# A change to a kernel

A Trainium2 kernel in Tile. Each change is traced through the code before it is run; then its result is given, and at the end why.

## The inputs

From the reference program:

~~~python
D_MODEL = 1024
BATCH = 1
SEQ = 512
DEPTH = 2
GRID_W = 64
CTX_LEN = 256
N_Q_HEADS = 8
N_KV_HEADS = 2
GQA_GROUP = N_Q_HEADS // N_KV_HEADS
HEAD_DIM = 128
ATTN_WIDTH = N_Q_HEADS * HEAD_DIM
KV_WIDTH = N_KV_HEADS * HEAD_DIM
ROPE_THETA = 10000.0
ROPE_FREQS = HEAD_DIM // 4
Q_BLOCK = 128
ATTN_SCALE = 1.0 / math.sqrt(HEAD_DIM)
GMLP_WIDTH = D_MODEL
GMLP_GROUPS = 4
GMLP_GROUP_DIM = GMLP_WIDTH // GMLP_GROUPS
CHUNK = 128
CONV_WIDTH = D_MODEL
CONV_KERNEL = 31
CONV_PAD = CONV_KERNEL // 2
N_BRANCHES = 3
D_FF = 4 * D_MODEL
EPS = 1e-6
Q_OFF = 0
K_OFF = Q_OFF + ATTN_WIDTH
V_OFF = K_OFF + KV_WIDTH
GU_OFF = V_OFF + KV_WIDTH
GV_OFF = GU_OFF + GMLP_WIDTH
CG_OFF = GV_OFF + GMLP_WIDTH
GATE_OFF = CG_OFF + 2 * CONV_WIDTH
IN_COLS = GATE_OFF + N_BRANCHES * D_MODEL
DEPTH_2 = 1
HEAD_DIM_2 = 64
GDN_HEADS = 6
GDN_CONV = 4
GDN_CHUNK = 64
GDN_WIDTH = GDN_HEADS * HEAD_DIM_2
NSA_HEADS = 6
NSA_KV_HEADS = 2
NSA_GROUP = NSA_HEADS // NSA_KV_HEADS
CMP_LEN = 32
WINDOW = 512
def setup_inputs(seed=0):
    out = dict(first_inputs(seed))
    for name, value in second_inputs(seed + 1).items():
        if name != "x":
            out[name + "_2"] = value
    return out
def setup_inputs(seed=0):
    import zlib
    import numpy as np
    out = dict(_drawn_inputs(seed))
    spreads = {}
    factors = {'ctx': 4.208,
     'q_norm_g': 8.0,
     'k_norm_g': 8.0,
     'conv_b': 7.147,
     'conv_norm_b': 8.0,
     'norm_mix_2': 5.479,
     'gdn_norm_2': 8.0,
     'nsa_q_norm_2': 8.0,
     'nsa_k_norm_2': 8.0,
     'cmp_pos_2': 6.276,
     'norm_ffn_2': 4.411}
    for name, (base, spread) in spreads.items():
        noise = np.random.default_rng([zlib.crc32(name.encode()), seed]).standard_normal(out[name].shape)
        drawn = base * np.exp(spread * noise) if base else spread * noise
        out[name] = __import__('jax').numpy.asarray(drawn.astype(out[name].dtype))
    for name, factor in factors.items():
        out[name] = (out[name] * factor).astype(out[name].dtype)
    return out
~~~

## The kernel

This version passes the check below. Parts that the changes do not touch are left out, as marked.

~~~python
import math
from contextlib import ExitStack
import numpy as np
import concourse.bass as bass
import concourse.tile as tile
from concourse import mybir
F32 = mybir.dt.float32
F32R = mybir.dt.float32r
AF = mybir.ActivationFunctionType
ALU = mybir.AluOpType
AX = mybir.AxisListType.X
PSUM = bass.MemoryType.PSUM
DRAM = bass.MemoryType.DRAM
P = 128
D = 1024
KT = 8
S = 512
NCTX = 256
EPS = 1e-6
CW = 256
Q0, K0, V0, GU0, GV0, CG0, CG1, GA0, GG0, GC0 = (
    0, 1024, 1280, 1536, 2560, 3584, 4608, 5632, 6656, 7680)
PC_MIXPRE, PC_MIXPOST, PC_FFPRE, PC_FFPOST, PC_CB, PC_CNG, PC_CNB, PC_GN = range(0, 64, 8)
# ... lines 24 to 29 left out
class FM:
    def __init__(self, b, n, T, dt, name, new=None):
        self.b, self.n, self.T, self.dt, self.name = b, n, T, dt, name
        self.new = new or b.t
        self.per = S // T
        self.tiles = {}
    def k(self, i):
        t = i // self.per
        if t not in self.tiles:
            self.tiles[t] = self.new(f"{self.name}{t}", self.dt)
        o = (i % self.per) * self.T
        return self.tiles[t][:, o:o + self.T]
class Cols:
    def __init__(self, fm, c0, c1):
        self.fm, self.c0, self.c1, self.T = fm, c0, c1, c1 - c0
    def k(self, i):
        return self.fm.k(i)[:, self.c0:self.c1]
class Tiles:
    def __init__(self, tiles):
        self.tiles, self.T = tiles, S
    def k(self, i):
        return self.tiles[i]
HALVES = ((0, 256), (256, 512))
NB = {"n": 5, "e": 2, "wr": 4, "wh": 4, "wl": 4, "gl": 3, "sm": 32, "t": 51}
class Parts:
    def __init__(self, b, n, T, dt, name, new=None):
        self.T = T
        self.parts = [FM(b, n, 256, dt, f"{name}{i}", new) for i in range(T // 256)]
    def cut(self, c0, c1):
        return [(self.parts[a // 256], a, a + 256) for a in range(c0, c1, 256)]
class Stream:
    def __init__(self, name, T, ctx):
        self.name, self.T, self.nt, self.ctx = name, T, T // P, ctx
        self.halves = HALVES if T == S else ((0, T),)
def advance(g, n=1):
    for _ in range(n):
# ... lines 66 to 68 left out
def interleave(a, b, na, nb):
    la = lb = True
    while la or lb:
        la = la and advance(a, na)
        lb = lb and advance(b, nb)
class Builder:
    def __init__(self, es, tc, I):
# ... lines 76 to 81 stand in the diff
        self.sp = ent(tc.tile_pool(name="sp", bufs=4))
        self.tp = ent(tc.tile_pool(name="tp", bufs=NB["t"]))
        self.dp = ent(tc.tile_pool(name="dp", bufs=1, space=DRAM))
        self.bg = []
        self.bg_rate = 0.0
        self.bg_acc = 0.0
        self.in_bg = False
    def nm(self, name):
        self.uid += 1
        return f"{name}_{self.uid}"
    def fy(self, name, dt=F32):
        return self.xp.tile([P, S], dt, tag="fy", bufs=self.nfy, name=self.nm(name))
    def t(self, name, dt=F32):
        return self.tp.tile([P, S], dt, tag="t", name=self.nm(name))
    def n(self, name, T=S, dt=F32):
        return self.sp.tile([P, S], dt, tag="n", bufs=NB["n"], name=self.nm(name))[:, 0:T]
    def e(self, name, T=S, dt=F32):
        return self.sp.tile([P, S], dt, tag="e", bufs=NB["e"], name=self.nm(name))[:, 0:T]
    def psum(self, name="g"):
        return self.ps.tile([P, 512], F32, tag="g", bufs=4, name=self.nm(name))
    def psum2(self, name="s"):
        if self.ps_y:
            return self.ps.tile([P, 512], F32, tag="y", bufs=4, name=self.nm(name))
        return self.ps.tile([P, 1024], F32, tag="s2", bufs=2, name=self.nm(name))
    def small(self, n, name="sm"):
        return self.sp.tile([P, 24], F32, tag="sm", bufs=NB["sm"], name=self.nm(name))[:, 0:n]
    def tick(self, w=1.0):
        if self.in_bg:
            return
        self.bg_acc += self.bg_rate * w
        while self.bg and self.bg_acc >= 1.0:
            self.bg_acc -= 1.0
            self.run_bg()
    def run_bg(self):
        self.in_bg = True
        self.bg.pop(0)()
        self.in_bg = False
    def flush_bg(self):
        while self.bg:
            self.run_bg()
        self.bg_acc = 0.0
    def keeping(self, load, passes=2, num=KT):
        kept = {}
        def run(number):
            n = NB["wh"] if number < passes - 1 else 0
            ks = list(range(num))[::-1] if number % 2 else list(range(num))
            for i, k in enumerate(ks):
                W = kept.pop(k, None)
                if W is None:
                    W = load(k)
                if i >= num - n:
                    kept[k] = W
# ... lines 134 to 141 stand in the diff
        lo = self.wp.tile([P, KT * P], F32R, tag="wl", bufs=NB["wl"], name=self.nm("wl"))[:, 0:n]
        nc.scalar.copy(hi, raw)
# ... lines 144 to 149 stand in the diff
        raw = self.wp.tile([P, KT * P], F32, tag="wr", bufs=NB["wr"], name=self.nm("wr"))
        nc.sync.dma_start(raw, ap)
        for u in range(2):
            hi, lo = self.t("wth", F32R), self.t("wtl", F32R)
            self.split(raw[:, u * S:(u + 1) * S], hi, lo)
            r += [[w[:, k * P:(k + 1) * P] for w in (hi, lo)] for k in range(4)]
        return r
    def mm3(self, ps, a, b, start, stop):
        mm = self.nc.tensor.matmul
        mm(ps, a[0], b[0], start=start, stop=False)
        mm(ps, a[0], b[1], start=False, stop=False)
        mm(ps, a[1], b[0], start=False, stop=stop)
    def gemm(self, ps, W, act, n=P, ks=range(KT), first=0, last=KT - 1):
# ... lines 163 to 172 stand in the diff
        for k in range(KT):
            self.mm3(ps, [x.k(k)[:, j * P:(j + 1) * P] for x in act], W[k], k == 0, k == KT - 1)
    def split(self, src, hi, lo):
        self.nc.scalar.copy(hi, src)
        self.nc.vector.tensor_sub(lo, src, hi.bitcast(F32))
    def colsum(self, acc, T, ps=None):
        ps = self.psum2("cs") if ps is None else ps
        for j in range(T // P):
            self.nc.tensor.matmul(ps[:, j:j + 1], acc[:, j * P:(j + 1) * P], self.ones, start=True, stop=True)
        return ps[:, :T // P]
    def rsqrt(self, ss, n, scale, post=None, rows=P):
        nc = self.nc
        v = self.small(n)[0:rows]
        nc.vector.tensor_scalar(v, ss, scale, EPS, op0=ALU.mult, op1=ALU.add)
        r = self.small(n)[0:rows]
        nc.gpsimd.tensor_tensor(r, v, self.mhalf[0:rows].to_broadcast([rows, n]), ALU.pow)
        if post is not None:
            r2 = self.small(n)[0:rows]
            nc.vector.tensor_scalar(r2, r, post, None, op0=ALU.mult)
            return r2
        return r
    def bcast(self, col, T, ps=None):
        ps = self.psum2("bc") if ps is None else ps
        for j in range(T // P):
            self.nc.tensor.transpose(ps[:, j * P:(j + 1) * P],
                                     col[:, j:j + 1].to_broadcast([P, P]), self.ident)
        return ps[:, :T]
    def add_sq(self, acc, src, k, tile, eng=None):
        nc = self.nc
        if k == 0:
            nc.scalar.activation(acc, src, AF.Square)
        else:
            sq = tile("sq", acc.shape[1])
            nc.scalar.activation(sq, src, AF.Square)
            (eng or nc.gpsimd).tensor_tensor(acc, acc, sq, ALU.add)
    def row_scale(self, acc, T):
        return self.rsqrt(self.colsum(acc, T), T // P, 1.0 / D)
    def norm_apply(self, x, T, bc, A, B, hi, lo, ks=range(KT)):
        nc = self.nc
        for k in ks:
            u = self.n("u", T)
            nc.vector.tensor_mul(u, x.k(k), bc)
            f = self.n("f", T)
            if B is None:
                nc.scalar.activation(hi.k(k), u, AF.Copy, scale=A[:, k:k + 1])
                nc.gpsimd.tensor_scalar(f, u, A[:, k:k + 1], 1.0, op0=ALU.mult, op1=ALU.mult)
            else:
                nc.scalar.activation(hi.k(k), u, AF.Identity, scale=A[:, k:k + 1], bias=B[:, k:k + 1])
                nc.gpsimd.tensor_scalar(f, u, A[:, k:k + 1], B[:, k:k + 1], op0=ALU.mult, op1=ALU.add)
            nc.vector.tensor_tensor(lo.k(k), f, hi.k(k).bitcast(F32), ALU.subtract)
    def new_act(self, T, name, n=KT):
        return [FM(self, n, T, F32R, name + "h"), FM(self, n, T, F32R, name + "l")]
    def load_x(self, dram, T, name):
        x = FM(self, KT, T, F32, name)
        per = S // T
        for k in range(0, KT, per):
            x.k(k)
            self.nc.sync.dma_start(x.tiles[k // per], dram[:, k * T:(k + per) * T])
        return x
    def load_half(self, x, dram, i):
        T = dram.shape[1] // KT
        src = dram.rearrange("p (k t) -> p k t", t=T)
        for k in range(0, KT, 2):
            x.k(k)
            self.nc.sync.dma_start(x.tiles[k // 2].rearrange("p (k t) -> p k t", t=256),
                                   src[:, k:k + 2, i * 256:i * 256 + 256])
    def store_half(self, x, dram, i):
        T = dram.shape[1] // KT
        dst = dram.rearrange("p (k t) -> p k t", t=T)
        for k, t in x.tiles.items():
            self.nc.sync.dma_start(dst[:, 2 * k:2 * k + 2, i * 256:i * 256 + 256],
                                   t.rearrange("p (k t) -> p k t", t=256))
    def store_x(self, x, dram):
        for i, t in x.tiles.items():
            self.nc.sync.dma_start(dram[:, i * S:(i + 1) * S], t)
    def setup(self):
        nc, I = self.nc, self.I
# ... lines 250 to 258 left out
    def setup_layers(self, pool):
        nc, I = self.nc, self.I
# ... lines 261 to 263 left out
        sc = pool.tile([P, 2 * KT], F32, name="scc")
        nc.scalar.activation(sc, self.cc, AF.Silu)
        self.st = pool.tile([P, KT, 32], F32, name="adast")
# ... lines 267 to 269 left out
        for l in range(2):
# ... lines 271 to 273 left out
            self.mod.append(pool.tile([P, 12, 2, 4], F32, name=f"mod{l}"))
    def setup_rope(self):
        nc, I, pool = self.nc, self.I, self.lp
# ... lines 277 to 281 left out
        nc, I, pool = self.nc, self.I, self.xp
# ... lines 283 to 289 left out
    def ada_jobs(self, l, c0, c1):
        nc = self.nc
        jobs = []
# ... lines 293 to 296 left out
            raw = self.wp.tile([P, KT * P], F32, tag="wr", bufs=NB["wr"], name=self.nm("wr"))
# ... lines 298 to 307 left out
        def end(c):
# ... lines 309 to 318 left out
            del v[c]
        for c in range(c0, c1):
            for g in range(4):
                jobs.append(lambda c=c, g=g: chunk(c, g))
                if g == 1 and c > c0:
                    jobs.append(lambda c=c: end(c - 1))
            jobs.append(lambda c=c: row(c))
        return jobs + [lambda: None, lambda: end(c1 - 1)]
    def vec(self, l, i, s):
        return self.mod[l][:, 2 * i:2 * i + 2, s, :]
    def fold(self, l, s, i, pc, plus_one, name):
        nc = self.nc
        r = self.lp.tile([P, KT], F32, tag=f"fold{s}_{i}", bufs=2, name=self.nm(name))
        g = self.pcol[l][:, pc:pc + KT].rearrange("p (a b) -> p a b", b=4)
        nc.vector.scalar_tensor_tensor(r.rearrange("p (a b) -> p a b", b=4), self.vec(l, i, s),
                                       1.0 if plus_one else 0.0, g, op0=ALU.add, op1=ALU.mult)
        return r
    def shift(self, l, s, i, name):
        r = self.lp.tile([P, KT], F32, tag=f"shift{s}_{i}", bufs=2, name=self.nm(name))
# ... lines 338 to 346 stand in the diff
        nc.scalar.activation(a, ps, AF.Copy, scale=g)
        r = self.n("rr", T)
        nc.scalar.activation(r[0:64], ps[64:128], AF.Copy, scale=g[64:128])
        nc.scalar.activation(r[64:128], ps[0:64], AF.Copy, scale=g[0:64])
        nc.vector.tensor_mul(a, a, self.cos[:, t0:t0 + T])
# ... lines 352 to 390 stand in the diff
        W = len(kvs) * 256
        nk = W // P
        vt = [[v.k(j) for v in V] for (K, V) in kvs for j in range(2)]
        qs, work = {}, {}
        def project(hd, part):
            if part == 0:
                qs[hd] = [self.psum("q")[:, :T], self.win(l, Q0 + hd * P)]
                self.gemm(*qs[hd], h, ks=range(0, 4))
                return
            ps, w = qs[hd]
            self.gemm(ps, w, h, ks=range(4, 8))
            sq = self.n("hsq", T)
            nc.scalar.activation(sq, ps, AF.Square)
            if st.ctx:
                a = self.n("qa", T)
                nc.scalar.activation(a, ps, AF.Copy, scale=g)
            else:
                a = self.rope(ps, T, 0, g)
            q = [self.t("qh", F32R)[:, :T], self.t("ql", F32R)[:, :T]]
            self.split(a, *q)
            qs[hd] = [q, sq]
        def stats(hd):
            q, sq = qs[hd]
            ss = self.colsum(sq, T, self.psum("cs"))
            qs[hd] = [q, self.rsqrt(ss, st.nt, 1.0 / P, post=1.0 / math.sqrt(P))]
# ... lines 416 to 448 left out
        def values(hd, qp):
            PT = work.pop((hd, qp))
            kv = hd // 4
# ... lines 452 to 461 left out
        for t in range(first, n + lv):
# ... lines 463 to 465 left out
            if nqp == 2:
                if 0 <= hd < 8:
                    project(hd, part)
                if part == 0 and 0 <= hd - 1 < 8:
                    stats(hd - 1)
            else:
                if 0 <= hd < 8:
                    project(hd, 0)
                    project(hd, 1)
                if 0 <= hd - 1 < 8:
                    stats(hd - 1)
            if 0 <= t - lv < n:
                values(*units[t - lv])
            if 0 <= t - lt < n:
# ... lines 480 to 485 stand in the diff
        for k in range(n):
            self.split(x.k(k), r[0].k(k), r[1].k(k))
        return r
    def branch(self, st, l, h, act, wname, gate0, merged, ahead, out=None):
        nc, T = self.nc, st.T
        sg = FM(self, KT, T, F32, "sg")
        def gate(k):
            pg = self.psum("pg")[:, :T]
            self.gemm(pg, self.win(l, gate0 + k * P), h)
            nc.scalar.activation(sg.k(k), pg, AF.Sigmoid)
            self.tick()
        for k in range(ahead):
            gate(k)
# ... lines 499 to 505 stand in the diff
                nc.vector.tensor_mul(sg.k(k), pb, sg.k(k))
                nc.gpsimd.tensor_tensor(merged.k(k), merged.k(k), sg.k(k), ALU.add)
            if out:
                self.split(merged.k(k), out[0].k(k), out[1].k(k))
            self.tick()
            if k + ahead < KT:
                gate(k + ahead)
    def gmlp(self, st, l, h):
        nc, T = self.nc, st.T
        gv = [[self.t("gv") for _ in range(2)] for _ in range(st.nt)]
        ss = [self.small(4) for _ in range(st.nt)]
        for c in range(4):
            W = self.win_tok(l, GV0 + c * CW)
            for j in range(st.nt):
                ps = self.psum("gv")[:, :CW]
                self.gemm_tok(ps, W, h, j)
                o = (c % 2) * CW
                dst = gv[j][c // 2][:, o:o + CW]
                nc.scalar.activation(dst, ps, AF.Gelu_apprx_tanh)
                junk = self.e("junk", CW)
                nc.scalar.activation(junk, dst, AF.Square, accum_out=ss[j][:, c:c + 1])
                self.tick(0.5)
        for j in range(st.nt):
            s1 = self.small(1)
            nc.vector.tensor_reduce(s1, ss[j], AX, ALU.add)
            rs = self.rsqrt(s1, 1, 1.0 / D)
# ... lines 532 to 534 left out
        pend = None
# ... lines 536 to 549 left out
        for k in range(KT):
# ... lines 551 to 556 left out
            pend = (k, u)
        finish(*pend)
        return act
    def conv_jobs(self, st, l, h, Y):
        nc, T = self.nc, st.T
        pc = self.pcol[l]
        jobs = []
# ... lines 564 to 594 left out
    def conv_act_jobs(self, st, l, Y, act):
        nc, T = self.nc, st.T
# ... lines 597 to 606 left out
            nc.vector.tensor_scalar(mu, self.colsum(v["ss"], T), 1.0 / D, None, op0=ALU.mult)
            v["mu"] = mu
        def square():
            bc = self.bcast(v["mu"], T)
# ... lines 611 to 615 left out
        def scale():
            v["rs"] = self.row_scale(v["acc"], T)
        def bcast():
            v["bc"] = self.bcast(v["rs"], T)
        def apply(k):
            nc.vector.tensor_mul(Y.k(k), Y.k(k), v["bc"])
# ... lines 622 to 630 left out
    def acc(self, T, name="acc"):
        return self.sp.tile([P, 256], F32, tag="acc", bufs=4, name=self.nm(name))[:, 0:T]
    def norm_jobs(self, x, T, rs, A, B, hv):
        v = {}
        def step(k):
            if k == 0:
                v["bc"] = self.bcast(rs() if callable(rs) else rs, T)
            self.norm_apply(x, T, v["bc"], A, B, *hv, ks=(k,))
        return [lambda k=k: step(k) for k in range(KT)]
    def chain_jobs(self, y, T, acc, G, x, A, B, hv, done=None):
        nc = self.nc
        v = {}
        def a():
            v["r"] = self.row_scale(acc(), T)
        def b():
            bc = self.bcast(v["r"], T)
            v["acc"] = self.acc(T, "xacc")
            for k in range(KT):
                u = self.n("ru", T)
                nc.vector.tensor_mul(u, y.k(k), bc)
                nc.vector.scalar_tensor_tensor(x.k(k), u, G[:, k:k + 1], x.k(k), op0=ALU.mult, op1=ALU.add)
                self.add_sq(v["acc"], x.k(k), k, self.n, nc.vector if k == KT - 1 else None)
        def c():
            v["r"] = self.row_scale(v["acc"], T)
        def d():
            self.norm_apply(x, T, self.bcast(v["r"], T), A, B, *hv)
            if done:
                done()
        nop = lambda: None
        return [a, b, nop, nop, nop, c, d]
    def spread(self, jobs, units):
# ... lines 662 to 674 stand in the diff
            self.spread(conv, 45.0)
            merged = FM(self, KT, T, F32, "m" + st.name)
            act = self.new_act(T, "os")
            for k in range(KT):
                self.split(O.k(k), act[0].k(k), act[1].k(k))
            del O
            self.branch(st, l, h, lambda: act, "w_attn_o", GA0, merged, 4)
            self.setup_gmlp(l)
            act = self.gmlp(st, l, h)
            self.branch(st, l, h, lambda: act, "w_gmlp_o", GG0, merged, 2)
            self.flush_bg()
        act = self.new_act(T, "c")
        self.spread(self.conv_act_jobs(st, l, Y, act), None)
        self.run_bg()
        out = self.new_act(T, "m" + st.name)
        def rest():
            self.spread(jobs(), 7.0 if st.ctx else None)
            return act
        self.branch(st, l, h, rest, "w_conv_o", GC0, merged, KT, out)
        self.flush_bg()
        return out
    def ff(self, sts, hs, w1, w2, pre, tail, after, jobs=()):
# ... lines 697 to 707 left out
        def up(k, W, si, c0, c1):
            T, q, k = c1 - c0, k // KT, k % KT
            ps = self.psum("f1")[:, :T]
            self.gemm(ps, W, [Cols(x, c0, c1) for x in hs[si]])
            r = self.e("relu", T)
            nc.scalar.activation(r, ps, AF.Relu)
            cut = (lambda x: [(x, c0, c1)]) if q < 3 else (lambda x: x.cut(c0, c1))
            parts = list(zip(*(cut(x) for x in hidden(q)[si])))
            for (hi, a, b), _ in parts:
                o = slice(a, b) if q < 3 else slice(0, 256)
                nc.scalar.activation(hi.k(k)[:, o], r[:, a - c0:b - c0], AF.Square)
            nc.gpsimd.tensor_tensor(r, r, r, ALU.mult)
            for (hi, a, b), (lo, _, _) in parts:
                o = slice(a, b) if q < 3 else slice(0, 256)
                nc.vector.tensor_tensor(lo.k(k)[:, o], r[:, a - c0:b - c0], hi.k(k)[:, o].bitcast(F32), ALU.subtract)
        def down(q, hid, k, W, si, c0, c1, acc=None, first=False):
            T = c1 - c0
            ps = self.psum("f2")[:, :T]
            seg = (lambda x: Cols(x, c0, c1)) if q < 3 else (lambda x: x.parts[c0 // 256])
            if q:
                self.gemm(ps, W, [seg(x) for x in hid[si]])
            else:
                self.gemm(ps, W, [seg(x) for x in hid[si]], ks=range(KT)[::-1], first=KT - 1, last=0)
            for y, a, b in ys[si].cut(c0, c1):
                p = ps[:, a - c0:b - c0]
                if q == 0:
                    nc.scalar.copy(y.k(k), p)
                else:
                    nc.vector.tensor_add(y.k(k), p, y.k(k))
                if acc is not None:
                    self.add_sq(acc, y.k(k), not first, self.e)
# ... lines 739 to 750 stand in the diff
        def last(passes):
            load = self.keeping(lambda k: self.wload(w2(k, 3)), len(passes))
            for n, (si, a, b) in enumerate(passes):
                acc = self.acc(b - a, "facc")
                for i, (k, W) in enumerate(load(n)):
                    down(3, hids[3], k, W, si, a, b, acc, i == 0)
                    self.tick()
                self.spread(tail(si, a, b, ys[si].parts[a // 256], lambda acc=acc: acc), None)
        for q in range(4):
            for si in [list(range(len(sts)))] if q < 3 else [[s] for s in range(len(sts))][::-1]:
                for k in range(KT + extra if q < 2 else q * KT, (q + 1) * KT):
                    W = self.wload(w1(k))
                    for s in si:
                        up(k, W, s, 0, sts[s].T)
                    self.tick()
                if q == 3 and si != [0]:
                    last([(si[0], 0, sts[si[0]].T)])
            if q < 3:
                hid = hids.pop(q)
                for k in range(KT):
                    W = self.wload(w2(k, q))
                    for si, st in enumerate(sts):
                        down(q, hid, k, W, si, 0, st.T)
                    self.tick()
                del hid
        self.flush_bg()
        last([(0, *c) for c in HALVES])
        del hids[3]
        after()
        self.flush_bg()
    def first_block(self):
# ... lines 782 to 792 stand in the diff
            for k in range(KT):
                self.add_sq(acc, x.k(k), k, self.n, nc.vector)
            r = self.row_scale(acc, T)
# ... lines 796 to 857 stand in the diff
                acc = self.acc(256, "wacc")
                for n, (k, W) in enumerate(load(i)):
                    ps = self.psum("wo")[:, :256]
                    self.gemm(ps, W, [Cols(m, c0, c1) for m in mg])
                    nc.scalar.copy(y.k(k), ps)
                    self.add_sq(acc, y.k(k), n, self.e)
                    self.tick()
                pre = self.chain_jobs(y, 256, lambda acc=acc: acc, G1[0], x, A2[0], B2[0],
                                      [Cols(z, c0, c1) for z in h2[0]],
                                      lambda x=x, i=i: self.store_half(x, dst, i))
# ... lines 868 to 873 stand in the diff
                s, i = sts[si].ctx, c0 // 256
                x = FM(self, KT, 256, F32, f"xn{s}{i}")
                if s:
                    self.load_half(x, dram["c1"], 0)
                else:
                    self.load_half(x, dram[f"x{2 * l + 1}"], i)
                if s not in h:
                    h[s] = self.new_act(sts[si].T, "hb" if last else "hn")
                hv = [Cols(z, c0, c1) for z in h[s]]
                if last:
                    return self.chain_jobs(y, T, acc, G2[s], x, self.nm2, None, hv,
                                           lambda: self.store_half(x, dram["x4"], i))
                An, Bn = self.fold(1, s, 1, PC_MIXPRE, True, "A"), self.shift(1, s, 0, "B")
                return self.chain_jobs(y, T, acc, G2[s], x, An, Bn, hv,
                                       None if s else lambda: self.store_half(x, dram["x2"], i))
            def after():
                if last:
                    self.project_pre(h[0])
                    return
# ... lines 893 to 899 stand in the diff
            del h2
            if not last:
                kvs = [kvs[0], kvs[1], kvs["c"]]
        return h[0], dram["x4"]
    def setup2(self):
        nc, I, pool = self.nc, self.I, self.bp
# ... lines 906 to 940 left out
        nc.scalar.activation(y, ps, AF.Copy, scale=col(3))
# ... lines 942 to 951 left out
        for hd in range(2):
# ... lines 953 to 959 left out
    def nsa_q(self, ps, t):
        nc = self.nc
        sq = self.n("nsq")
# ... lines 963 to 970 left out
    def nsa_q_stats(self, t):
        nc = self.nc
        tp = self.psum2("nqt")
        sq = self.nsq.pop(t)
# ... lines 975 to 1039 left out
    def project_pre(self, h):
        I = self.I
# ... lines 1042 to 1045 left out
        for c0, c1 in HALVES:
# ... lines 1047 to 1059 left out
    def project_first(self, h):
        I = self.I
# ... lines 1062 to 1071 left out
        nc, I = self.nc, self.I
# ... lines 1073 to 1095 left out
    def k_tok(self, h):
# ... lines 1097 to 1100 left out
        W = [[w[:, k * n:(k + 1) * n] for w in Wc] for Wc in self.Wk for k in range(Wc[0].shape[1] // n)]
        for j in range(4):
# ... lines 1103 to 1105 left out
            sq = self.e("ksq", CW)
            nc.scalar.activation(sq, ps[:, :CW], AF.Square)
            ss = self.small(4)
# ... lines 1109 to 1112 left out
    def kv_tok(self, h):
# ... lines 1114 to 1116 left out
        W = self.wload_tok(self.I["w_in2t"])
        for j in range(4):
# ... lines 1119 to 1121 left out
            if j % 2:
# ... lines 1123 to 1126 left out
                nc.scalar.activation(self.ksx[:, 32:] if x == 0 else self.kwf, tp, AF.Copy,
                                     scale=self.c["c2"][:, 37 + x:38 + x])
                yield
    def compress(self, i):
# ... lines 1131 to 1135 left out
        for hd in range(2):
# ... lines 1137 to 1145 left out
                raw = self.wp.tile([P, KT * P], F32, tag="wr", bufs=NB["wr"], name=self.nm("cw1"))
# ... lines 1147 to 1155 left out
        tp = self.psum2("hidT")
# ... lines 1157 to 1162 left out
        for hd in range(2):
# ... lines 1164 to 1170 left out
        sq = self.n("csq")[0:31, 0:P]
        nc.scalar.activation(sq, po, AF.Square)
        ss = self.small(2)[0:31]
# ... lines 1174 to 1178 left out
        tp = self.psum2("kcT")[:, 0:31]
        nc.tensor.transpose(tp, kc, self.ident[0:31, 0:31])
        nc.scalar.activation(self.ksx[:, 0:31], tp, AF.Copy, scale=c["c2"][:, 39:40])
    def gdn_prep(self):
# ... lines 1183 to 1189 left out
        def rows(p):
            tps = {}
            for what in "kqv":
# ... lines 1193 to 1201 left out
                sq = self.n("gsq")
                nc.scalar.activation(sq, tp, AF.Square)
                ss = self.small(8)
# ... lines 1205 to 1268 left out
    def gdn_inverse(self):
# ... lines 1270 to 1281 left out
        def mm4(ps, a, b):
            for x in range(4):
                xs = slice(x * P, (x + 1) * P)
# ... lines 1285 to 1361 left out
    def gdn_scan(self):
        nc, c = self.nc, self.c
        h64 = lambda a: a.rearrange("p (a b) -> p a b", b=64)
        bc = lambda a: a.unsqueeze(2).to_broadcast([a.shape[0], a.shape[1], 64])
# ... lines 1366 to 1370 left out
        state = lambda: self.bp.tile([P, 384], F32, tag="S", bufs=3, name=self.nm("S"))
        St = state()
        nc.gpsimd.memset(St, 0.0)
        oT, late = {}, {}
        def out1(j, po):
            o = oT[j] = self.t("oT")[:, 0:384]
            nc.vector.tensor_mul(h64(o), h64(po[:, 0:384]), bc(self.rq[:, j, :]))
            sq = self.n("osq", 384)
            nc.scalar.activation(sq, o, AF.Square)
            ss = self.small(6)
# ... lines 1381 to 1426 left out
    def out2(self, k, src):
        hi, lo = self.t("y2h", F32R), self.t("y2l", F32R)
        self.split(src, hi, lo)
        self.y2[0][k], self.y2[1][k] = hi, lo
    def nsa(self):
# ... lines 1432 to 1437 left out
        def scores(n, i):
# ... lines 1439 to 1445 left out
            if i == 0:
# ... lines 1447 to 1451 left out
                sc, sk, sw = s[:, 0:32], s[:, 32:160], s[:, 160:288]
            else:
# ... lines 1454 to 1457 left out
                sc, sk, sw = s[:, 0:32] if o else None, s[:, o:o + w], s2[:, 0:w]
# ... lines 1459 to 1569 left out
    def second_block(self, h, xin, out):
        nc, I = self.nc, self.I
        sx = Stream("x", S, 0)
        xd = self.dp.tile([P, KT * S], F32, name="x5")
        self.y2 = [{}, {}]
        with self.tc.tile_pool(name="bp", bufs=1) as self.bp:
# ... lines 1576 to 1581 left out
        h2 = self.new_act(S, "h4")
        pre = []
        load = self.keeping(lambda k: self.wload(I["w_out2"][k, 0]))
        for i, (c0, c1) in enumerate(HALVES):
# ... lines 1586 to 1595 left out
            def scale(acc=acc, v=v):
# ... lines 1597 to 1601 left out
            pre = [scale, apply]
# ... lines 1603 to 1614 left out
        with self.tc.tile_pool(name="ff2", bufs=1) as self.xp:
            self.ff([sx], [h2], lambda n: I["w_ff1_2"][n, 0], lambda n, q: I["w_ff2_2"][n, q], pre, tail,
                    lambda: None)
def build(tc, I, out):
    with ExitStack() as es:
        b = Builder(es, tc, I)
        b.setup()
        with tc.tile_pool(name="lp", bufs=1) as lp:
            b.ps_y = False
            with tc.tile_pool(name="ps", bufs=4, space=PSUM) as b.ps:
# ... lines 1625 to 1627 left out
        with tc.tile_pool(name="ps2", bufs=4, space=PSUM) as b.ps:
# ... lines 1629 to 1645 left out
    T, N = x.shape
# ... lines 1647 to 1655 left out
def layout(i):
# ... lines 1657 to 1678 left out
    qkv, z, ba, q, kv, gate, u = np.split(w, [1152, 1536, 1548, 1932, 2700, 2718], axis=1)
# ... lines 1680 to 1707 left out
    same = (a[:, None] // 64) == (a[None] // 64)
# ... lines 1709 to 1712 left out
    sc = (a % 64)[:, None] - np.arange(64)[None]
# ... lines 1714 to 1729 left out
    for g, wd in enumerate((2, 4, 8, 16)):
# ... lines 1731 to 1747 left out
~~~

## The check

Each version is built for the chip and then run in the instruction-level simulator with its race detector on. The run must end, and the outputs must be finite and agree with the reference within bounds. A version can fail by a data race, a semaphore race, a deadlock, NaN or inf, wrong values, a read of memory that it has not written, or a refusal by the build. The simulator fills memory that was never written with NaN and refuses most reads of bytes that still belong to an earlier tile. Tile gives a tile its slot at its first write; tiles of one tag take their slots in the order in which the code first writes them, while other ready work may be reordered; a deadlock over slots is found when the kernel is built.

## Change 1, to the kernel above

~~~diff
--- before.py
+++ after.py
@@ -76,6 +76,7 @@
         self.tc, self.nc, self.I = tc, tc.nc, I
         self.uid = 0
         self.wcount = self.pool_share = 0
+        self.wmode, self.wd = None, {}
         ent = es.enter_context
         self.cp = ent(tc.tile_pool(name="cp", bufs=1))
         self.wp = ent(tc.tile_pool(name="wp", bufs=2))
@@ -134,8 +135,16 @@
                 yield k, W
                 del W
         return run
-    def wload(self, ap, n=KT * P):
+    def wload(self, ap, n=KT * P, key=None):
         nc = self.nc
+        if key and self.wmode == "load":
+            self.wcount += 1
+            r = []
+            for u, tag in enumerate(("wr", "wr") if self.wcount % 3 == 0 else ("wh", "wl")):
+                w = self.wp.tile([P, KT * P], F32R, tag=tag, bufs=NB[tag], name=self.nm(tag))[:, 0:n]
+                nc.sync.dma_start(w.bitcast(F32), self.wd[key][u][:, 0:n])
+                r.append(w)
+            return r
         raw = self.wp.tile([P, KT * P], F32, tag="wr", bufs=NB["wr"], name=self.nm("wr"))[:, 0:n]
         nc.sync.dma_start(raw, ap)
         hi = self.wp.tile([P, KT * P], F32R, tag="wh", bufs=NB["wh"], name=self.nm("wh"))[:, 0:n]
@@ -144,6 +153,10 @@
         self.wcount += 1
         eng = nc.gpsimd if self.pool_share and self.wcount % self.pool_share == 0 else nc.vector
         eng.tensor_tensor(lo, raw, hi.bitcast(F32), ALU.subtract)
+        if key and self.wmode == "store" and key not in self.wd:
+            self.wd[key] = [self.dp.tile([P, KT * P], F32, name=self.nm("wd")) for _ in range(2)]
+            for w, d in zip((hi, lo), self.wd[key]):
+                nc.sync.dma_start(d[:, 0:n], w.bitcast(F32))
         return hi, lo
     def wload_t(self, ap):
         nc, r = self.nc, []
@@ -163,10 +176,10 @@
         for k in ks:
             w = W[k] if len(W) == KT else [w[:, k * n:(k + 1) * n] for w in W]
             self.mm3(ps, w, [x.k(k) for x in act], k == first, k == last)
-    def wload_tok(self, ap):
+    def wload_tok(self, ap, key=None):
         r = []
         for u in range(2):
-            W = self.wload(ap[u])
+            W = self.wload(ap[u], key=key and key + (u,))
             r += [[w[:, k * CW:(k + 1) * CW] for w in W] for k in range(4)]
         return r
     def gemm_tok(self, ps, W, act, j):
@@ -338,9 +351,9 @@
         self.nc.vector.tensor_copy(r.rearrange("p (a b) -> p a b", b=4), self.vec(l, i, s))
         return r
     def win(self, l, c0):
-        return self.wload(self.I["w_in"][l, c0 // P, 0])
+        return self.wload(self.I["w_in"][l, c0 // P, 0], key=("w_in", l, c0))
     def win_tok(self, l, c0):
-        return self.wload_tok(self.I["w_in_t"][l, (c0 - GV0) // CW if c0 >= GV0 else 4])
+        return self.wload_tok(self.I["w_in_t"][l, (c0 - GV0) // CW if c0 >= GV0 else 4], ("w_in_t", l, c0))
     def rope(self, ps, T, t0, g):
         nc = self.nc
         a = self.n("ra", T)
@@ -352,39 +365,50 @@
         nc.gpsimd.tensor_tensor(r, r, self.sin[:, t0:t0 + T], ALU.mult)
         nc.vector.tensor_add(a, a, r)
         return a
-    def kv(self, st, l, h, c0, c1):
-        nc, T = self.nc, c1 - c0
-        hv = [Cols(x, c0, c1) for x in h]
+    def kv(self, l, parts):
+        nc = self.nc
         g = self.pcol[l][:, PC_KN:PC_KN + 1]
-        K, V = self.new_act(T, "k" + st.name, 2), self.new_act(256, "v" + st.name, T // P)
-        pend = []
+        r, pend = [], []
+        hv = [[Cols(x, c0, c1) for x in h] for _, h, c0, c1 in parts]
+        for i, (st, h, c0, c1) in enumerate(parts):
+            T = c1 - c0
+            r.append([(self.new_act(256, "k" + st.name, 2), self.new_act(256, "v" + st.name, 2))
+                      for _ in range(T // 256)])
+        Wk = [None, None]
         for m in range(2):
-            ps = self.psum("k")[:, :T]
-            self.gemm(ps, self.win(l, K0 + m * P), hv)
-            sq = self.n("ksq", T)
-            nc.scalar.activation(sq, ps, AF.Square)
-            if st.ctx:
-                a = self.n("ka", T)
-                nc.scalar.activation(a, ps, AF.Copy, scale=g)
-            else:
-                a = self.rope(ps, T, c0, g)
-            pend.append((a, sq))
-            self.tick()
+            Wk[m] = self.win(l, K0 + m * P)
+            for i, (st, h, c0, c1) in enumerate(parts):
+                T = c1 - c0
+                ps = self.psum("k")[:, :T]
+                self.gemm(ps, Wk[m], hv[i])
+                sq = self.n("ksq", T)
+                nc.scalar.activation(sq, ps, AF.Square)
+                if st.ctx:
+                    a = self.n("ka", T)
+                    nc.scalar.activation(a, ps, AF.Copy, scale=g)
+                else:
+                    a = self.rope(ps, T, c0, g)
+                pend.append((i, m, T, a, sq))
+                self.tick()
         W = self.win_tok(l, V0)
-        for j in range(T // P):
-            ps = self.psum("v")[:, :CW]
-            self.gemm_tok(ps, W, hv, j)
-            self.split(ps, V[0].k(j), V[1].k(j))
-            if j == 0:
-                ss = [self.colsum(sq, T) for _, sq in pend]
-                rs = [self.rsqrt(x, T // P, 1.0 / P) for x in ss]
-            self.tick()
-        for m, (a, sq) in enumerate(pend):
-            bc = self.bcast(rs[m], T)
+        ss = None
+        for i, (st, h, c0, c1) in enumerate(parts):
+            for j in range((c1 - c0) // P):
+                ps = self.psum("v")[:, :CW]
+                self.gemm_tok(ps, W, hv[i], j)
+                V = r[i][j // 2][1]
+                self.split(ps, V[0].k(j % 2), V[1].k(j % 2))
+                if ss is None:
+                    ss = [self.colsum(sq, T) for _, _, T, _, sq in pend]
+                    rs = [self.rsqrt(x, p[2] // P, 1.0 / P) for x, p in zip(ss, pend)]
+                self.tick()
+        for x, (i, m, T, a, sq) in zip(rs, pend):
+            bc = self.bcast(x, T)
             nc.vector.tensor_mul(a, a, bc)
-            self.split(a, K[0].k(m), K[1].k(m))
-        return K, V
-    def attention(self, st, l, h, kvs, fill=()):
+            for u, (K, _) in enumerate(r[i]):
+                self.split(a[:, u * 256:u * 256 + 256], K[0].k(m), K[1].k(m))
+        return [kv for x in r for kv in x]
+    def attention(self, st, l, h, kvs, fill=(), beside=()):
         nc, T, nqp = self.nc, st.T, st.nt // 2
         g = self.pcol[l][:, PC_QN:PC_QN + 1]
         O = FM(self, KT, T, F32, "o" + st.name)
@@ -480,6 +504,10 @@
                 turn(*units[t - lt])
             if t in (-1, 0) and fill:
                 fill.pop(0)()
+            if beside:
+                beside.pop(0)()
+        for j in beside:
+            j()
         return O
     def split_fm(self, x, n, T, name):
         r = self.new_act(T, name, n)
@@ -499,7 +527,7 @@
         act = act()
         for k in range(KT):
             pb = self.psum("pb")[:, :T]
-            self.gemm(pb, self.wload(self.I[wname][l, k, 0]), act)
+            self.gemm(pb, self.wload(self.I[wname][l, k, 0], key=(wname, l, k)), act)
             if wname == "w_attn_o":
                 nc.vector.tensor_mul(merged.k(k), pb, sg.k(k))
             else:
@@ -662,13 +690,13 @@
         self.flush_bg()
         self.bg = list(jobs)
         self.bg_rate = len(self.bg) / units + 1e-6 if units else 1.0
-    def mixer(self, st, l, h, kvs, early=(), jobs=lambda: ()):
+    def mixer(self, st, l, h, kvs, early=(), jobs=lambda: (), beside=()):
         nc, T = self.nc, st.T
         with self.tc.tile_pool(name=f"mx{st.name}{l}", bufs=1) as self.xp:
             Y = FM(self, KT, T, F32, "y" + st.name)
             conv = self.conv_jobs(st, l, h, Y)
             fill, conv = conv[:2], conv[2:]
-            O = self.attention(st, l, h, kvs, fill)
+            O = self.attention(st, l, h, kvs, fill, beside)
             n = len(conv) // (len(early) + 1)
             for i, j in enumerate(early):
                 conv.insert((n + 1) * (i + 1) - 1, j)
@@ -739,12 +767,9 @@
         extra = len(sts) == 1
         self.spread(pre, None)
         load = self.keeping(lambda k: self.wload(w1(k)), num=KT + extra)
-        for n, (c0, c1) in enumerate(HALVES):
+        for n, (si, c0, c1) in enumerate([(0, *c) for c in HALVES] if extra else [(0, 0, S), (1, 0, NCTX)]):
             for k, W in load(n):
-                for si in range(1, len(sts)):
-                    if not n:
-                        up(k, W, si, 0, sts[si].T)
-                up(k, W, 0, c0, c1)
+                up(k, W, si, c0, c1)
                 self.tick()
             if n == 0:
                 self.spread(jobs, 45.0)
@@ -782,11 +807,11 @@
         nc, I = self.nc, self.I
         sx, sc = Stream("x", S, 0), Stream("c", NCTX, 1)
         dram = {n: self.dp.tile([P, KT * (S if n[0] == "x" else NCTX)], F32, name=n)
-                for n in ("x1", "x2", "x3", "x4", "c1", "yc")}
+                for n in ("x1", "x2", "x3", "x4", "c1")}
         jobs = self.ada_jobs(0, 0, 4)
         for j in jobs[:-1]:
             j()
-        ci = self.load_x(I["ctxT"], NCTX, "ci")
+        ci, xi = self.load_x(I["ctxT"], NCTX, "ci"), self.load_x(I["xT"], S, "xi")
         rs = {}
         def stats(s, x, T):
             acc = self.n("acc", T)
@@ -796,62 +821,41 @@
             rs[s] = self.lp.tile([P, T // P], F32, name=f"rs{s}")
             nc.vector.tensor_copy(rs[s], r)
         stats(1, ci, NCTX)
+        stats(0, xi, S)
         jobs[-1]()
         self.setup_rope()
         h, kvs = {}, []
         for l in range(2):
             last = l == 1
-            A = [self.fold(l, s, 1, PC_MIXPRE, True, "A") for s in range(2)]
-            B = [self.shift(l, s, 0, "B") for s in range(2)]
             if not last:
-                h[1] = self.new_act(NCTX, "hc")
+                A = [self.fold(l, s, 1, PC_MIXPRE, True, "A") for s in range(2)]
+                B = [self.shift(l, s, 0, "B") for s in range(2)]
+                h[1], h[0] = self.new_act(NCTX, "hc"), self.new_act(S, "hx")
                 self.norm_apply(ci, NCTX, self.bcast(rs[1], NCTX), A[1], B[1], *h[1])
-                del ci
-                kvc = self.kv(sc, l, h[1], 0, NCTX)
-                self.pool_share = 2
-                xs = {}
-                def more():
-                    xs["x"] = self.load_x(I["xT"], S, "xi")
-                    return [lambda: stats(0, xs["x"], S)]
-                mg = self.mixer(sc, l, h[1], [kvc], jobs=more)
-                xi = xs.pop("x")
-                self.pool_share = 0
-                h[0] = self.new_act(S, "hx")
-                self.spread(self.norm_jobs(xi, S, rs[0], A[0], B[0], h[0]), 7.0)
-                y = FM(self, KT, NCTX, F32, "yc")
-                self.run_bg()
-                for k in range(KT):
-                    ps = self.psum("woc")[:, :NCTX]
-                    self.gemm(ps, self.wload(I["w_out"][l, k, 0]), mg)
-                    nc.scalar.copy(y.k(k), ps)
-                    self.tick()
-                self.flush_bg()
-                self.store_x(y, dram["yc"])
-                del xi, y
-                kvs = [self.kv(sx, l, h[0], *c) for c in HALVES] + [kvc]
+                self.norm_apply(xi, S, self.bcast(rs[0], S), A[0], B[0], *h[0])
+                del ci, xi
+                kvc, = self.kv(l, [(sc, h[1], 0, NCTX)])
+                hd = [self.dp.tile([P, KT * NCTX], F32, name=f"hc{i}") for i in range(2)]
+                for x, d in zip(h.pop(1), hd):
+                    for i, t in x.tiles.items():
+                        nc.sync.dma_start(d[:, i * S:(i + 1) * S], t.bitcast(F32))
+                kvs = self.kv(l, [(sx, h[0], 0, S)]) + [kvc]
+                self.wmode = "store"
             late = {}
             h2, sts = [], [sx]
-            def context():
+            def folds():
                 late["G1"] = [self.fold(l, s, 2, PC_MIXPOST, False, "G1") for s in range(2)]
                 late["A2"] = [self.fold(l, s, 4, PC_FFPRE, True, "A2") for s in range(2)]
                 late["B2"] = [self.shift(l, s, 3, "B2") for s in range(2)]
                 late["G2"] = [self.fold(l, s, 5, PC_FFPOST, False, "G2") for s in range(2)]
-                if last:
-                    return ()
-                y, x = self.load_x(dram["yc"], NCTX, "yc"), self.load_x(I["ctxT"], NCTX, "xc")
-                acc = self.acc(NCTX, "cacc")
-                for k in range(KT):
-                    self.add_sq(acc, y.k(k), k, self.n)
-                h2.append(self.new_act(NCTX, "hc2"))
-                sts.append(sc)
-                return self.chain_jobs(y, NCTX, lambda: acc, late["G1"][1], x, late["A2"][1], late["B2"][1],
-                                       h2[0], lambda: self.store_x(x, dram["c1"]))
-            mg = self.mixer(sx, l, h[0], kvs, self.ada_jobs(0, 4, 12) if not last else (), context)
+                return ()
+            mg = self.mixer(sx, l, h[0], kvs, self.ada_jobs(0, 4, 12) if not last else (), folds)
+            h.pop(0)
             G1, A2, B2, G2 = (late[n] for n in ("G1", "A2", "B2", "G2"))
             h2.insert(0, self.new_act(S, "hx2"))
             src, dst = (I["xT"] if l == 0 else dram["x2"]), dram[f"x{2 * l + 1}"]
             pre = []
-            load = self.keeping(lambda k: self.wload(I["w_out"][l, k, 0]))
+            load = self.keeping(lambda k: self.wload(I["w_out"][l, k, 0], key=("w_out", l, k)))
             for i, (c0, c1) in enumerate(HALVES):
                 x, y = FM(self, KT, 256, F32, f"xm{i}"), FM(self, KT, 256, F32, f"yx{i}")
                 self.load_half(x, src, i)
@@ -868,6 +872,29 @@
                 if i == 0:
                     self.spread(pre, None)
             del x, y, mg
+            if not last:
+                self.wmode = "load"
+                sts.append(sc)
+                h[1] = [FM(self, KT, NCTX, F32R, f"hc{p}") for p in "hl"]
+                for x, d in zip(h[1], hd):
+                    for i in range(4):
+                        x.k(2 * i)
+                        nc.sync.dma_start(x.tiles[i].bitcast(F32), d[:, i * S:(i + 1) * S])
+                self.bg = []
+                mg = self.mixer(sc, l, h[1], [kvc], beside=list(pre))
+                del h[1], kvc
+                x, y = self.load_x(I["ctxT"], NCTX, "xc"), FM(self, KT, NCTX, F32, "yc")
+                acc = self.acc(NCTX, "cacc")
+                for k in range(KT):
+                    ps = self.psum("woc")[:, :NCTX]
+                    self.gemm(ps, self.wload(I["w_out"][l, k, 0], key=("w_out", l, k)), mg)
+                    nc.scalar.copy(y.k(k), ps)
+                    self.add_sq(acc, y.k(k), k, self.e)
+                h2.append(self.new_act(NCTX, "hc2"))
+                pre = self.chain_jobs(y, NCTX, lambda acc=acc: acc, G1[1], x, A2[1], B2[1], h2[1],
+                                      lambda x=x: self.store_x(x, dram["c1"]))
+                del x, y, mg
+                self.wmode = None
             h, kvs, xn = {}, {}, {}
             def tail(si, c0, c1, y, acc):
                 T = c1 - c0
@@ -893,7 +920,7 @@
                 for key, st, c in (("c", sc, (0, NCTX)), (0, sx, HALVES[0]), (1, sx, HALVES[1])):
                     if key == 1:
                         self.flush_bg()
-                    kvs[key] = self.kv(st, 1, h[st.ctx], *c)
+                    kvs[key], = self.kv(1, [(st, h[st.ctx], *c)])
             with self.tc.tile_pool(name=f"ff{l}", bufs=1) as self.xp:
                 self.ff(sts, h2, lambda n: I["w_ff1"][l, n, 0], lambda n, q: I["w_ff2"][l, n, q], pre, tail, after,
                         self.ada_jobs(1, 0, 12) if not last else ())
~~~

### Trace

1. The diff in order.
- `__init__`: adds `wmode=None` and `wd={}`.
- `wload`: gains `key`. Mode "load" DMAs two F32R tiles (tags `wr`,`wr` or `wh`,`wl`) from DRAM; mode "store" writes hi and lo to two new `dp` tiles.
- `wload_tok`, `win`, `win_tok`, `branch`: pass keys.
- `kv`: takes a list of parts, works up to 512 columns, returns one (K,V) per 256 columns.
- `attention`, `mixer`: `beside` jobs, one per turn.
- `ff`: the first passes become (0,0,512),(1,0,256) with two streams.
- `first_block`: context mixer moves after the x mixer; `hc` is spilled to DRAM; `yc` DRAM, `more` and `pool_share = 2` go.

2. Does every "load" key exist? `self.wd[key]` raises KeyError otherwise. "store" is set after both `kv` calls, so the x mixer at l=0 and the `w_out` loop run in it. Attention gives ("w_in",0,hd*128) for hd 0..7, gmlp gives ("w_in_t",0,2560+256c,u), the gates three times 8 columns, and the branches `w_attn_o`, `w_gmlp_o`, `w_conv_o` for k 0..7. The context mixer takes the same code with the same l, so the same keys. `w_out` is stored in the first `keeping` pass, whose `range(num)` covers all 8; pass 2 is stopped by `key not in self.wd`. The convolution's loads are left out; if they use `win`, their columns come from `l` and `k`, since `conv_jobs(st, l, h, Y)` is shared. Calls without a key fall through to the ordinary path. `kv` runs with `wmode` None both at l=0 and in `after`, because `self.wmode = None` follows the context `w_out`.

3. Do the spilled weights share one `dp` slot (bufs=1)? `self.nm("wd")` gives each a distinct name, and `x1`..`c1` are likewise separate by name in one comprehension. Size: about 96 keys times two times 128×1024×4 B, near 100 MB of a 24 GiB memory. Store and load touch the same dp tile, so the read-after-write is Tile's to order. The slice `[:, 0:n]` is 1024 columns on both sides.

4. Are the DMA operands legal? The Trainium skill's DMA page says casts need the GpSimd queue and that a float32r destination always casts. Here `w.bitcast(F32)` makes both sides F32, so `nc.sync` moves raw bits. The bits are those that `nc.scalar.copy(hi, raw)` and the subtraction wrote as F32R, so the context gets identical weights. Whether a builder check wants an F32R matmul operand to be written by an F32R instruction, the Trainium skill does not say; this stays a residual risk.

5. Weight slots in load mode. wcount%3==0 takes two `wr` of 4, else one `wh` and one `wl` of 4. A gmlp token load holds two wloads: one `wr` pair and one `wh`/`wl` pair, or two `wh`/`wl` pairs. Unkeyed `raw` loads also use `wr`, one each, and are done after the split. `gemm` follows its load at once in gates and branches. In the context attention, `project(hd, 0)` and `project(hd, 1)` are adjacent. No more than 4 of a tag are held.

6. `kv` by hand for (sx, 0, 512). r[0] gets two pairs. m=0: psum [P,512], one bank; sq0, a0, rr0 in tag `n`. m=1: sq1, a1, rr1; with rr0 finished, five live against bufs 5, as rr1 ends in `tensor_add`. The first V trip then runs `colsum`, freeing sq0 and sq1. j=0..3: pair j//2 and `k(j % 2)` give (0,0),(0,1),(1,0),(1,1). `rsqrt(x, 4, ...)` fits `small` 24. Then `bcast(x, 512)` fits an s2 tile; u=0,1 split a[:, 0:256] and a[:, 256:512]. The RoPE offset is c0=0, so columns 0..511. Context: one pair, one unpacked by `kvc, =`; `after` passes 256 columns and also unpacks one. The order becomes [half0, half1, kvc], as attention's `len(kvs) * 256` expects.

7. Start of first_block. `stats(0, xi, S)` writes `rs[0]` before its `bcast`. Tag `t` then: ci 4, xi 8, hc 8, hx 16 = 36 of 51. Folds of indices 0 and 1 need `ada_jobs(0, 0, 4)`, ended by `jobs[-1]()`. At l=1, A and B are not formed and nothing later reads them there. Spill of `hc`: four tiles of 512 columns each into [P, 2048]; the reload calls `x.k(2 * i)`, which creates tile i for i=0..3, and DMAs columns i*512. All eight tiles are written before the mixer reads them.

8. `t` slots in the context attention, the deadlock question. Live: h2[0] 16, xm1 4, yx1 4, hc 8, kvc 4, O up to 4, Y up to 4 = 44. The x attention had hx 16, kv 12, O 8, Y 8 = 44 in the same 51, leaving out the `qh`/`ql` tiles and counting Y as full, although the jobs that write Y are spread only after `attention` returns. Probability tiles are left out, but nk is 2 blocks for context against 6 for x. Heads in flight may be more, since each unit is a head; yet O grows only with the units while xm1 and yx1 end with the chain's 7 jobs. Later: 16+8+Y 4+merged 4+act 8+sg 4 = 44. After the mixer: h2 16, mg 8, x 4, y 4, hc2 8 = 40. No shortage appears.

9. Is x's second half complete and ordered? With i=0, `spread(pre, None)` queues 7 jobs at rate 1.0, and the i=1 loop ticks 8 times, so `self.bg = []` drops nothing. The i=1 chain goes in by `list(pre)`: one job per turn, and the loop runs at least 8 turns; `for j in beside` catches leftovers. Its `bcast` takes an s2 slot beside the scores, whose lines are left out; the readers of earlier scores do not need this `bcast`, so they can go ahead. Tag `n` use is short-lived, with one `hsq` held.

10. Does the `ff` read h2 before it is written? h2[0] is full after `beside`. The new `pre` is the context chain writing h2[1], first read in pass n=1. Pass 0 has 8 ticks at rate 1.0 for 7 jobs, and `spread(jobs, 45.0)` flushes at n==0 anyway. `store_x(x, dram["c1"])` precedes the tail's `load_half`. With one stream, `extra` is true and the passes are HALVES as before. `up` at c1-c0=512 uses one bank and one `e` tile of 512.

11. Names: `G1[1]`, `A2[1]`, `B2[1]` come from `late`, set by `folds` in `rest()` after `flush_bg` ran the early ada jobs. `h.pop(0)` follows the mixer's use; `h` is rebuilt by `tail` and `return h[0]` finds it. `del h[1], kvc` happens once, at l=0; l=1 takes kvs from `after`. The removed `pool_share = 2` leaves 0, which picks VectorE.

12. Weighing: no certain fault was found. The riskiest new access is the F32R tile filled by `nc.sync.dma_start(w.bitcast(F32), self.wd[key][u][:, 0:n])`, closed by the matching store under the same key with the same bits. Left over are a refusal over F32R producers and a slot deadlock through unseen attention lines. The forecast is that it will pass.

Verdict before the run: it passes the check (chance of passing: 73 in 100).

### Result

The version deadlocked.

~~~text
DeadlockException: Deadlock detected!
Tile sg2_1182_5560 (needed by I-5561, InstActivation from kernel.py::523) is waiting for a slot of tag 't' of pool 'tp' (bufs=51); all of that tag's slots are held by gh0_1039_4813, gh1_1052_4879, gh2_1064_4936, gh3_1077_4997, gh4_1089_5058, gh5_1116_5198, gh6_1128_5259, gh7_1133_5282, gl0_1040_4814, gl1_1053_4880, gl2_1065_4937, gl3_1078_4998, gl4_1090_5059, gl5_1117_5199, gl6_1129_5260, gl7_1134_5283, hxh0_95_414, hxh1_99_422, hxh2_103_430, hxh3_107_438, hxh4_111_446, hxh5_115_454, hxh6_119_462, hxh7_123_470, hxl0_96_417, hxl1_100_425, hxl2_104_433, hxl3_108_441, hxl4_112_449, hxl5_116_457,  [cut]
Tile adat_1214_5755 (needed by I-5756, InstMatmult from kernel.py::324) is waiting for a slot of tag 'g' of pool 'ps' (bufs=4); all of that tag's slots are held by pb_1200_5668, pg_1176_5525, pg_1191_5619, pg_1207_5717.
Tile wh_1248_5966 (needed by I-5968, InstTensorCopy from kernel.py::152) is waiting for a slot of tag 'wh' of pool 'wp' (bufs=4); all of that tag's slots are held by wh_1218_5773, wh_1226_5827, wh_1234_5871, wh_1240_5914.
Tile wr_1273_6128 (needed by I-6129, InstDMACopy from kernel.py::149) is waiting for a slot of tag 'wr' of pool 'wp' (bufs=4); all of that tag's slots are held by wr_1247_5964, wr_1253_6008, wr_1260_6045, wr_1266_6082.
If the tiles on a line above must be live at the same time, raise bufs= for their tag or give some of them another tag.
  line 1770, in kernel: with tile.TileContext(nc, schedule_with_timeline_sim=True) as tc:
~~~

## Trying a fix

Tag `t` (51 slots) is full when the gmlp `branch` of the first x mixer needs `sg2`; the other lines are likely followers. The visible names are 16 `g` tiles and 14 of the 16 `hx` tiles, then the list is cut. Another 8 are `merged`, 2 are `sg0` and `sg1`, and `Y` fills from queued jobs towards 8: 50, or 51 with `sg2`. Before the change `kvc` was last read in x's attention. Now `mixer(sc, l, h[1], [kvc], ...)` reads it afterwards, so its K and V, hi and lo, hold 4 more slots throughout, and the progress of `Y` only decides when the tag overflows. This repair releases these four during the x mixer. `hc` is already spilled for this reason; `kvc` needs the same, since 4 more slots would cost SBUF of unknown room.

~~~diff
--- before.py
+++ after.py
@@ -840,4 +840,7 @@
                     for i, t in x.tiles.items():
                         nc.sync.dma_start(d[:, i * S:(i + 1) * S], t.bitcast(F32))
+                kd = self.dp.tile([P, 4 * S], F32, name="kvd")
+                for i, x in enumerate(kvc[0] + kvc[1]):
+                    nc.sync.dma_start(kd[:, i * S:(i + 1) * S], x.tiles[0].bitcast(F32))
                 kvs = self.kv(l, [(sx, h[0], 0, S)]) + [kvc]
                 self.wmode = "store"
@@ -882,4 +885,8 @@
                         nc.sync.dma_start(x.tiles[i].bitcast(F32), d[:, i * S:(i + 1) * S])
                 self.bg = []
+                kvc = (self.new_act(NCTX, "kd", 2), self.new_act(NCTX, "vd", 2))
+                for i, x in enumerate(kvc[0] + kvc[1]):
+                    x.k(0)
+                    nc.sync.dma_start(x.tiles[0].bitcast(F32), kd[:, i * S:(i + 1) * S])
                 mg = self.mixer(sc, l, h[1], [kvc], beside=list(pre))
                 del h[1], kvc
~~~

The old `kvc` tiles now end with x's attention and the spill, so the x mixer returns to its former count of `t` slots. Each of the four FMs is one fully written 512-column tile, so the copy is complete. The context attention starts with 16 + 8 + 8 + 4 = 36 slots, of which 8 drain through the `beside` jobs. The main risk is a second deadlock there, or a PSUM cycle between those jobs and the left-out attention lines. Chance of passing: 73 in 100.

The patched version passed the check.

The pass confirms that four fewer `t` slots held through the x mixer are enough, and that the context mixer's unseen attention lines bring no second deadlock; the patched version was not run on a chip. That `kvc` was among the holders is read from the code and borne out by the pass, since the printed list is cut before its names. The try's 2 for `sg0` and `sg1` is an upper count: no `pb` of k = 0 or k = 1 is left among the holders of tag `g`, so both products had been formed, and these two tiles may already have been free. The count does not need them, because `hx`, the `g` tiles, `merged`, a full `Y` and `kvc` make 52. It cures the fault. It gives up keeping `kvc` in SBUF, for four stores and four loads through DRAM. `"t": 51` in `NB` is the other place to mend, if SBUF has room, which no run tested.

## Why change 1 failed

The deciding rule stands under "The check": tiles of one tag are first written in the order in which the code writes them. The context mixer's tiles therefore cannot go ahead of `sg2` to release `kvc`, and `sg2` cannot wait for a reader that comes later. Before the change the context mixer ran first, so the x attention was the last reader of `kvc` and freed its slots before the gmlp branch.

On a chip. The build stops while the instructions are being ordered, so no program exists and nothing reaches a chip.

The trace in hindsight. Step 8 went wrong. It counted the context mixer in detail, but for the x mixer only the attention: "The x attention had hx 16, kv 12, O 8, Y 8 = 44". It then closed with "No shortage appears". The x mixer's gmlp branch was never summed. The unchecked assumption was that `kvc` is released after the x attention as before.

The printed `[kvc]` in the later context mixer, with `del h[1], kvc` after it, shows otherwise: 16 + 16 + 8 + 8 + 4 = 52 against `"t": 51`.

Step 7 looked at the move of `hc` to DRAM without asking why `kvc` was not moved too.

Step 3's "about 96" keys stands as an estimate. The printed calls give 32 for `w_in`, 8 for `w_in_t`, 24 for the branches and 8 for `w_out`, 72 in all. The column blocks at `GU0`, `CG0` and `CG1`, 8 tiles each, would add 24 if the left-out gmlp and convolution lines load them through `win`. Step 4's residual doubt about F32R bitcasts is not a fault in the check: the patched version keeps those DMAs, adds more of the same kind, and passes.

To carry over. When a change moves a later reader of a tile past another phase, add that tile to the phase's slot sum at each of its peaks, not only where the tile is read. Here the four `kvc` tiles had to be counted in the gmlp branch of the x mixer.
